# A change to a kernel

A Trainium2 kernel in raw Bass. Each change is traced through the code before it is run; then its result is given, and at the end why.

## The inputs

From the reference program:

~~~python
D_MODEL = 2048
BATCH = 1
SEQ = 256
DEPTH = 2
PE_DIM = 256
ATTN_HEADS = 8
ATTN_HEAD_DIM = 128
ATTN_WIDTH = ATTN_HEADS * ATTN_HEAD_DIM
MOBA_BLOCK = 256
MOBA_TOPK = 3
Q_CHUNK = 128
ROPE_DIM = ATTN_HEAD_DIM // 4
ROPE_THETA = 500000.0
SSD_WIDTH = D_MODEL - ATTN_WIDTH
SSD_HEAD_DIM = 64
SSD_HEADS = SSD_WIDTH // SSD_HEAD_DIM
SSD_GROUPS = 2
SSD_HEADS_PER_GROUP = SSD_HEADS // SSD_GROUPS
SSD_STATE = 128
SSD_CONV = 4
SSD_CHUNK = 256
SSD_CONV_DIM = SSD_WIDTH + 2 * SSD_GROUPS * SSD_STATE
MIX_WIDTH = ATTN_WIDTH + SSD_WIDTH
IN_PROJ_DIM = 3 * ATTN_WIDTH + SSD_WIDTH + SSD_CONV_DIM + SSD_HEADS
D_FF = 5632
FFN_CONV = 3
DEEPNORM_ALPHA = (2 * DEPTH) ** 0.25
DEEPNORM_BETA = (8 * DEPTH) ** -0.25
LN_EPS = 1e-5
RMS_EPS = 1e-6
kernel_name = "hybrid_moba_ssd_convffn_deepnorm"
~~~

The reference program's inputs, by name, type and shape:

~~~text
x: float32 [1, 256, 2048]
p: float32 [2, 1, 256, 256]
positions: int32 [1, 256]
w_in: float32 [2, 2048, 5648]
attn_norm_g: float32 [2, 1024]
ssd_conv_w: float32 [2, 4, 1536]
ssd_conv_b: float32 [2, 1536]
ssd_dt_bias: float32 [2, 16]
ssd_a_log: float32 [2, 16]
ssd_d: float32 [2, 16]
ssd_norm_g: float32 [2, 1024]
w_out: float32 [2, 2048, 2048]
ln1_g: float32 [2, 2048]
ln1_b: float32 [2, 2048]
w_up: float32 [2, 2048, 11264]
ffn_conv_w: float32 [2, 3, 11264]
ffn_conv_b: float32 [2, 11264]
w_down: float32 [2, 5632, 2048]
w_pe_gate: float32 [2, 2048, 2048]
w_pe_proj: float32 [2, 256, 2048]
ln2_g: float32 [2, 2048]
ln2_b: float32 [2, 2048]
~~~

## The kernel

This version passes the check below. Parts that the changes do not touch are left out, as marked.

~~~python
from contextlib import ExitStack
import numpy as np
import concourse.bass as bass
from concourse import mybir
F32 = mybir.dt.float32
F32R = mybir.dt.float32r
I32 = mybir.dt.int32
ACT = mybir.ActivationFunctionType
ALU = mybir.AluOpType
AX_X = mybir.AxisListType.X
P = 128
D_MODEL, SEQ, DEPTH, PE_DIM = 2048, 256, 2, 256
HALVES = SEQ // P
KT = D_MODEL // P
CHUNK = 512
CHUNKS = D_MODEL // CHUNK
HEADS, HD = 8, 128
ATTN_WIDTH = HEADS * HD
SSD_HEADS, SSD_HD, SSD_GROUPS = 16, 64, 2
XBC_TILES, X_TILES, Z_TILES = 12, 8, 8
# ... lines 21 to 24 left out
ALPHA = float((2 * DEPTH) ** 0.25)
LN_EPS, RMS_EPS = 1e-5, 1e-6
# ... lines 27 to 31 left out
U_QK = U_Z + Z_TILES
U_WS = U_QK + 16
# ... lines 34 to 41 left out
UNITS = U_DN2 + FF2 // 4 * CHUNKS
# ... lines 43 to 45 left out
G_QK = G_Z + Z_TILES
G_WS = G_QK + 8
# ... lines 48 to 56 left out
RAW, RING, BANKS = 2, 4, 4
AHEAD = RING - 1
WS_ORDER = [(0, 0), (1, 0), (0, 1), (1, 1), (2, 0), (2, 1), (3, 0), (3, 1)]
MIXES = 2 + HEADS // 2
assert UNITS % RING == 0 and GROUPS % BANKS == 0
C_XW, C_XB, C_SN, C_AN, C_D = 0, 48, 60, 68, 76
# ... lines 63 to 70 stand in the diff
    _part = float(np.floor(_rest / _bits) * _bits)
    TWO_PI_PARTS.append(_part)
    _rest -= _part
TWO_PI_PARTS.append(float(_rest))
ROUND = 1.5 * 2.0 ** 23
V_CHAIN = 1024
G_CHAIN = 256
def build(nc, x_tok, pT, pos, weights, wdt, cols, cols_in, rows, gb, consts, out):
    with ExitStack() as ctx:
        ctx.enter_context(nc.allow_non_contiguous_dma(reason="small parameter rows"))
        place = [(nc.sbuf_base + 31) // 32 * 32]
        def keep(name, shape, dt=F32):
            size = int(np.prod(shape[1:])) * 4
            t = nc.alloc_sbuf_tensor_at(name, shape, dt, offset=place[0])
            place[0] += (size + 31) // 32 * 32
            return t
        hT = keep("hT", [P, KT, 2 * SEQ], F32R)
        acc = keep("acc", [P, HALVES, D_MODEL])
        raw = [keep(f"raw{i}", [P, UNIT]) for i in range(RAW)]
        split = [keep(f"split{i}", [P, 2, UNIT], F32R) for i in range(RING)]
        cst = keep("cst", [P, CONSTS])
        col = keep("col", [P, COLS])
        col_in = keep("col_in", [P, 2 * KT])
        row = keep("row", [P, 32])
        cos = keep("cos", [P, HALVES, 32])
        sin = keep("sin", [P, HALVES, 32])
# ... lines 97 to 103 stand in the diff
        xpad = [keep(f"xpad{i}", [P, 3 + SEQ]) for i in range(2)]
        region = place[0]
        def at(name, kib, shape, dt=F32):
            off = region + int(kib * 1024)
            assert off + int(np.prod(shape[1:])) * 4 <= nc.sbuf_usable_end, name
            return nc.alloc_sbuf_tensor_at(name, shape, dt, offset=off)
        xbT = at("xbT", 0, [P, X_TILES, SEQ])
        bcT = at("bcT", 8, [P, 4, SEQ])
        zs = at("zs", 12, [P, Z_TILES, SEQ])
# ... lines 113 to 120 left out
        sq = [at(f"sq{i}", 65 + i, [P, SEQ]) for i in range(2)]
        rms_s = at("rms_s", 67, [P, SEQ])
        rope = xpad[0][:, 3:3 + SEQ].rearrange("p (a n) -> p a n", a=2)
        tmp = xpad[1][:, 3:3 + SEQ]
        conv = [at(f"conv{i}", 49 + i, [P, SEQ]) for i in range(2)]
        oT = at("oT", 0, [P, HEADS, SEQ])
# ... lines 127 to 144 left out
        gp = [ctx.enter_context(nc.psum_tensor(f"gp{i}", [P, 512], F32)) for i in range(BANKS)]
        xq = [ctx.enter_context(nc.psum_tensor(f"xq{i}", [P, 512], F32)) for i in range(4)]
        ident, ones, tri = cst[:, K_ID:K_ID + P], cst[:, K_ONE:K_ONE + P], cst[:, K_TRI:K_TRI + P]
        amask = cst[:, K_AMASK:K_AMASK + 384]
        smask = cst[:, K_SMASK:K_SMASK + 256]
        def sem(name):
            return ctx.enter_context(nc.semaphore(name))
        raw_in = [sem(f"raw_in{i}") for i in range(RAW)]
        x_in = [sem(f"x_in{c}") for c in range(CHUNKS)]
        pos_in, start_in, par_in, col_in_in, p_in, gb_in, gbl_in, out_in = (sem(n) for n in (
            "pos_in", "start_in", "par_in", "col_in_in", "p_in", "gb_in", "gbl_in", "out_in"))
# ... lines 156 to 162 stand in the diff
        da_ready, acs_mm, acs_ready, acsT_mm, acsT_ready = (sem(n) for n in (
            "da_ready", "acs_mm", "acs_ready", "acsT_mm", "acsT_ready"))
        xconv_done, xsilu_done, zsilu_done, cb_mm, cb_ready, xt_mm, xdt_ready = (sem(n) for n in (
            "xconv_done", "xsilu_done", "zsilu_done", "cb_mm", "cb_ready", "xt_mm", "xdt_ready"))
        row_mm, seg_done, segexp_done, m_done, y_mm, y_read = (sem(n) for n in (
# ... lines 168 to 174 stand in the diff
        prT_mm, prT_ready, o_mm, osq_done, orms_mm, on_done = (sem(n) for n in (
            "prT_mm", "prT_ready", "o_mm", "osq_done", "orms_mm", "on_done"))
        ln_norm, ln_mm, ln_aff, ln_res = (sem(n) for n in ("ln_norm", "ln_mm", "ln_aff", "ln_res"))
        p_hi, p_ready, gate_read = sem("p_hi"), sem("p_ready"), sem("gate_read")
        col_in_set = sem("col_in_set")
        half_done = sem("half_done")
        factors_ready, fin_norm, fin_done = sem("factors_ready"), sem("fin_norm"), sem("fin_done")
        conv_done, silu_done, prod_done, ffhi_done, ff_ready = (sem(n) for n in (
# ... lines 183 to 185 left out
        def _(sp):
# ... lines 187 to 203 left out
            sp.wait_ge(lo_done, DEPTH * UNITS - RAW + 1)
# ... lines 205 to 213 left out
        def _(pool):
# ... lines 215 to 218 left out
            with pool.Fori(0, DEPTH) as l:
                count = [0]
                def link(ins):
                    count[0] += 1
                    ins.then_inc(g_chain, 1)
                    pool.wait_ge(g_chain, G_CHAIN * l + count[0])
# ... lines 225 to 311 left out
        def _(act):
# ... lines 313 to 316 left out
            with act.Fori(0, DEPTH) as l:
                def hi(i, u=None, step=0):
                    more, more_raw = (0, 0) if u is None else (step * u, step // RAW * u)
                    act.wait_ge(raw_in[i % RAW], 16 * (UNITS // RAW * l + more_raw + i // RAW + 1))
                    act.wait_ge(unit_used, UNITS * l + more + i + 1)
                    s.activation(split[i % RING][:, 0, :], raw[i % RAW][:, :], ACT.Copy).then_inc(hi_done, 1)
# ... lines 323 to 333 left out
                for i in range(U_V + 2, U_XBC):
                    if i == U_V + 3:
                        act.wait_ge(ang_done, 1)
                        s.activation(sin[:, :, 0:16], angle[:, 0, :].rearrange("p (h f) -> p h f", f=16), ACT.Sin,
                                     scale=-1.0)
                        s.activation(sin[:, :, 16:32], angle[:, 0, :].rearrange("p (h f) -> p h f", f=16), ACT.Sin)
                        for part in range(2):
                            last = s.activation(cos[:, :, 16 * part:16 * part + 16],
                                                angle[:, 1, :].rearrange("p (h f) -> p h f", f=16), ACT.Sin)
                        last.then_inc(trig_done, 1)
                    if i == U_V + 5:
                        act.wait_ge(par_in, 48 * l + 48)
                        s.activation(wdt_s[:, :, 0:16], wdt_raw[:, :, :], ACT.Copy).then_inc(wdt_hi, 1)
                    hi(i + AHEAD)
                s.activation(row[:, 16:32], row[:, 16:32], ACT.Exp).then_inc(a_exp, 1)
                act.wait_ge(dt_pre, l + 1)
                s.activation(dtx[:, 2, :], dtx[:, 1, :], ACT.Exp, scale=-1.0).then_inc(dt_exp, 1)
# ... lines 351 to 355 left out
                for j in range(Z_TILES):
                    hi(U_Z + j + AHEAD)
                    act.wait_ge(gemm_evac, BANKS + GROUPS * l + G_Z + j + 1)
                    s.activation(zs[:, j, :], zs[:, j, :], ACT.Silu).then_inc(zsilu_done, 1)
                def y_square(j):
                    act.wait_ge(yg_done, X_TILES * l + j + 1)
# ... lines 362 to 371 stand in the diff
                    s.activation(dst[:, h0:h0 + 2, :], xq[3][:, :].rearrange("p (h t) -> p h t", h=2), ACT.Copy
                                 ).then_inc(qkT_ready, 1)
                for h in range(SSD_HEADS):
                    act.wait_ge(seg_done, SSD_HEADS * l + h + 1)
# ... lines 376 to 394 stand in the diff
                    t, st = sco[h % 2], stat[:, h % 2, :]
                    s.activation(t[:, 0:128], t[:, 0:128], ACT.Exp, bias=st[:, 0:1], accum_out=st[:, 2:3])
                    s.activation(t[:, 128:384], t[:, 128:384], ACT.Exp, bias=st[:, 1:2], accum_out=st[:, 3:4]
                                 ).then_inc(exp_done, 1)
                def head_prT(h):
                    act.wait_ge(prT_mm, HEADS * l + h + 1)
                    if h >= 2:
                        act.wait_ge(o_mm, HEADS * l + h - 1)
                    s.activation(prT[h % 2][:, :], xq[1][:, 0:384], ACT.Copy).then_inc(prT_ready, 1)
                def head_out(h):
                    act.wait_ge(o_mm, HEADS * l + h + 1)
                    if h >= 2:
                        act.wait_ge(orms_mm, HEADS * l + h - 1)
                    s.activation(oT[:, h, :], xq[2][:, 0:SEQ], ACT.Copy)
                    s.activation(sq[h % 2][:, :], xq[2][:, 0:SEQ], ACT.Square).then_inc(osq_done, 1)
                for h in range(HEADS):
# ... lines 411 to 416 stand in the diff
                    if h >= 2:
                        head_out(h - 2)
                    if h >= 1:
                        head_prT(h - 1)
                    if h == 5:
# ... lines 422 to 430 stand in the diff
                    act.wait_ge(gemm_evac, BANKS + GROUPS * l + g)
                    for half in range(HALVES):
                        s.activation(emb[:, half, c * CHUNK:(c + 1) * CHUNK], gp[(g + half) % BANKS][:, :], ACT.Copy
                                     ).then_inc(gemm_evac, 1)
                head_out(HEADS - 2)
                head_prT(HEADS - 1)
# ... lines 437 to 444 stand in the diff
                    mix_hi(kt, oT[:, kt:kt + 2, :], 2)
                hi(U_PA + 1 + AHEAD)
                for i in range(U_WA, U_PB - 1):
                    hi(i + AHEAD)
# ... lines 449 to 452 left out
                for i in range(U_PB + 4, U_UP1):
                    c, r = divmod(i - U_GATE, 4)
                    hi(i + AHEAD)
                    if r == 3:
                        act.wait_ge(unit_used, RING + UNITS * l + i + 1)
# ... lines 458 to 466 left out
                for first, tiles, u0, d0 in ((0, FF1, U_UP1, U_DN1), (FF1, FF2, U_UP2, U_DN2)):
# ... lines 468 to 470 left out
                    with act.Fori(0, tiles // 2 - 1) as u:
                        for b in range(2):
                            i = u0 + 2 + 2 * b
                            act.wait_ge(prod_done, FF_TILES * l + 2 * u + (first + b + 3))
                            s.activation(ffT[:, bass.ds(2 * u + b, 1), 0:SEQ].rearrange("p a n -> p (a n)"),
                                         prod[b][:, :], ACT.Copy).then_inc(ffhi_done, 1)
# ... lines 477 to 479 left out
                    last = tiles - 2
                    act.wait_ge(prod_done, FF_TILES * l + first + last + 3)
                    s.activation(ffT[:, last, 0:SEQ], prod[0][:, :], ACT.Copy).then_inc(ffhi_done, 1)
# ... lines 483 to 485 left out
                    act.wait_ge(prod_done, FF_TILES * l + first + last + 4)
                    s.activation(ffT[:, last + 1, 0:SEQ], prod[1][:, :], ACT.Copy).then_inc(ffhi_done, 1)
                    if first == 0:
# ... lines 489 to 491 left out
                        act.wait_ge(unit_used, RING + UNITS * l + U_UP2)
# ... lines 493 to 497 left out
            for half in range(HALVES):
                t = acc[:, half, 0:CHUNK]
                s.activation(t, t, ACT.Identity, scale=ln[:, half, 2:3], bias=ln[:, half, 3:4]).then_inc(fin_norm, 1)
        @block.vector
        def _(dve):
# ... lines 503 to 506 left out
            v.memset(ln[:, :, 2], 1.0)
            v.memset(ln[:, :, 3], 0.0)
            v.memset(col_in[:, KT:2 * KT], 0.0)
            v.memset(col_in[:, 0:KT], 1.0).then_inc(col_in_set, 1)
            start = [0]
            def first(ins):
                start[0] += 1
                ins.then_inc(v_chain, 1)
                dve.wait_ge(v_chain, start[0])
# ... lines 516 to 521 stand in the diff
            first(last)
            first(v.tensor_scalar(ang[:, 3, :], ang[:, 2, :], float(1 / (2 * np.pi)), None, ALU.mult))
            first(v.tensor_scalar(ang[:, 3, :], ang[:, 3, :], ROUND, None, ALU.add))
            first(v.tensor_scalar(ang[:, 3, :], ang[:, 3, :], ROUND, None, ALU.subtract))
            for part in TWO_PI_PARTS:
                first(v.scalar_tensor_tensor(ang[:, 2, :], ang[:, 3, :], -part, ang[:, 2, :], ALU.mult, ALU.add))
            PI = 3.1415925
            first(v.tensor_scalar(angle[:, 0, :], ang[:, 2, :], PI, -PI, ALU.min, ALU.max))
            first(v.tensor_scalar(ang[:, 2, :], ang[:, 2, :], float(np.pi / 2), None, ALU.add))
# ... lines 531 to 533 left out
            with dve.Fori(0, DEPTH) as l:
                count = [start[0]]
                def link(ins):
                    count[0] += 1
                    ins.then_inc(v_chain, 1)
                    dve.wait_ge(v_chain, V_CHAIN * l + count[0])
                def lo(i, u=None, step=0):
                    more = 0 if u is None else step * u
                    dve.wait_ge(hi_done, UNITS * l + more + i + 1)
                    v.tensor_tensor(split[i % RING][:, 1, :], raw[i % RAW][:, :],
                                    split[i % RING][:, 0, :].bitcast(F32), ALU.subtract).then_inc(lo_done, 1)
                def group(g, i, more=0):
                    dve.wait_ge(unit_used, UNITS * l + more + (RING + i + 1))
                    return gp[g % BANKS]
                def sum_parts(g, i, dst, more=0):
                    bank = group(g, i, more)
                    v.tensor_reduce(dst, bank[:, :].rearrange("p (a t) -> p t a", a=2), AX_X, ALU.add
                                    ).then_inc(gemm_evac, 1)
                def normalise(c):
                    for half in range(HALVES):
                        t = acc[:, half, c * CHUNK:(c + 1) * CHUNK]
                        last = v.tensor_scalar(t, t, ln[:, half, 2:3], ln[:, half, 3:4], ALU.mult, ALU.add)
                    last.then_inc(ln_norm, 1)
                def split_hT(n, unit):
                    for kt in range(KT):
                        dve.wait_ge(ln_aff, 2 * KT * l + KT * n + kt + 1)
                        link(v.tensor_copy(hT[:, kt, 0:SEQ], lnf[kt % 2][:, :]))
                        v.tensor_tensor(hT[:, kt, SEQ:2 * SEQ], lnf[kt % 2][:, :], hT[:, kt, 0:SEQ].bitcast(F32),
                                        ALU.subtract).then_inc(hT_ready, 1)
# ... lines 563 to 590 left out
                for half in range(HALVES):
                    t = dtx[:, 0, 16 * half:16 * half + 16]
                    last = v.tensor_tensor(t, t, row[:, 0:16], ALU.add)
# ... lines 594 to 610 left out
                def taps(xp, o, w, n, b):
                    link(v.tensor_scalar(o[:, :], xp[:, 3:3 + SEQ], w(n - 1), b, ALU.mult, ALU.add))
                    for k in range(n - 1):
                        last = v.scalar_tensor_tensor(o[:, :], xp[:, 4 - n + k:4 - n + k + SEQ], w(k), o[:, :],
# ... lines 615 to 618 left out
                for j in range(XBC_TILES):
# ... lines 620 to 624 left out
                    taps(xp, o, lambda k: col[:, C_XW + 4 * j + k:C_XW + 4 * j + k + 1], 4,
                         col[:, C_XB + j:C_XB + j + 1]).then_inc(xconv_done, 1)
                    if j == 3:
                        dve.wait_ge(acs_mm, l + 1)
                        v.tensor_copy(acs[:, :, :], xq[1][:, 0:32].rearrange("p (h n) -> p h n", h=2)
# ... lines 630 to 636 stand in the diff
                    if j in (1, 2):
                        dve.wait_ge(cb_mm, SSD_GROUPS * l + j)
                        v.tensor_copy(cb[:, j - 1, :], xq[j][:, 0:384]).then_inc(cb_ready, 1)
                    if 3 <= j < 7:
                        half, q = (j - 3) // 2, (j - 3) % 2
                        dve.wait_ge(xt_mm, 4 * l + j - 2)
                        bank = xq[3 if j % 2 else 0]
                        v.tensor_tensor(xdt[:, half, CHUNK * q:CHUNK * (q + 1)].rearrange("p (h d) -> p h d", d=SSD_HD),
                                        bank[:, :].rearrange("p (h d) -> p h d", d=SSD_HD),
                                        dtx[:, 10, 16 * half + 8 * q:16 * half + 8 * q + 8].unsqueeze(2)
                                        .to_broadcast([P, 8, SSD_HD]), ALU.mult).then_inc(xdt_ready, 1)
                    lo(U_Z + j + AHEAD)
                def qk_out(c):
                    for half in range(HALVES):
                        if c >= 2:
                            dve.wait_ge(qkT_mm, 8 * l + 2 * c - 2)
                        v.tensor_copy(qk_tok[c % 2][:, half, :], group(G_QK + 2 * c + half, U_QK + 4 * c + 3)[:, :]
                                      ).then_inc(gemm_evac, 1)
                def y_gate(j):
                    dve.wait_ge(y_mm, SSD_HEADS * l + 2 * j + 2)
                    v.scalar_tensor_tensor(tmp, xbT[:, j, :], col[:, C_D + j:C_D + j + 1], xq[1][:, 0:SEQ],
                                           ALU.mult, ALU.add).then_inc(y_read, 1)
# ... lines 659 to 677 stand in the diff
                    dve.wait_ge(row_mm, SSD_HEADS * l + h + 1)
                    if h >= 2:
                        dve.wait_ge(m_done, SSD_HEADS * l + h - 1)
                    v.scalar_tensor_tensor(seg[h % 2][:, 0:256], xq[0][:, 0:256], acs[:, 0, h:h + 1], smask[:, 0:256],
                                           ALU.subtract, ALU.add)
                    v.scalar_tensor_tensor(seg[h % 2][:, 256:384], xq[0][:, 128:256], acs[:, 1, h:h + 1],
                                           smask[:, 0:128], ALU.subtract, ALU.add).then_inc(seg_done, 1)
# ... lines 685 to 699 stand in the diff
                    if h == 0:
                        dve.wait_ge(m_done, SSD_HEADS * l + SSD_HEADS)
                    if h >= 2:
                        dve.wait_ge(prT_mm, HEADS * l + h - 1)
                    v.scalar_tensor_tensor(t[:, :], xq[0][:, 0:384], SCALE, amask, ALU.mult, ALU.add
                                           ).then_inc(sc_read, 1)
                    dve.wait_ge(sc_read, HEADS * l + h + 1)
                    v.tensor_reduce(st[:, 0:1], t[:, 0:128], AX_X, ALU.max, negate=True)
                    v.tensor_reduce(st[:, 1:2], t[:, 128:384], AX_X, ALU.max, negate=True).then_inc(max_done, 1)
                def head_probs(h):
                    t, st = sco[h % 2], stat[:, h % 2, :]
                    dve.wait_ge(exp_done, HEADS * l + h + 1)
                    link(v.reciprocal(st[:, 4:6], st[:, 2:4]))
                    v.tensor_scalar(t[:, 0:128], t[:, 0:128], st[:, 4:5], None, ALU.mult)
                    v.tensor_scalar(t[:, 128:384], t[:, 128:384], st[:, 5:6], None, ALU.mult).then_inc(prob_done, 1)
                def out_rows(g, i, c, half, keep_scale, more=0, dc=None):
                    bank = group(g, i, more)
                    t = (acc[:, half, c * CHUNK:(c + 1) * CHUNK] if dc is None
                         else acc[:, half, bass.ds(dc + c * CHUNK, CHUNK)])
                    if keep_scale:
                        v.scalar_tensor_tensor(t, t, ALPHA, bank[:, :], ALU.mult, ALU.add).then_inc(gemm_evac, 1)
                    else:
                        v.tensor_tensor(t, t, bank[:, :], ALU.add).then_inc(gemm_evac, 1)
                for h in range(HEADS):
                    if h == 3:
                        dve.wait_ge(ln_res, 1 + 4 * CHUNKS * l + 2 * CHUNKS)
                    if h in (3, 4, 6):
                        c = {3: 0, 4: 1, 6: 2}[h]
                        for half in range(HALVES):
# ... lines 729 to 753 stand in the diff
                lo(U_PA + 1 + AHEAD)
                def rows_and_stats(g, i, c, early=None):
                    if early:
                        dve.wait_ge(half_done, 2 * l + early)
                        t = acc[:, 0, c * CHUNK:(c + 1) * CHUNK]
                        v.tensor_tensor(t, t, gp[g % BANKS][:, :], ALU.add).then_inc(gemm_evac, 1)
# ... lines 760 to 766 left out
                    for half in range(HALVES):
                        dve.wait_ge(gemm_evac, BANKS + GROUPS * l + g + half + 1)
                        last = v.bn_stats(bn[:, half, 6 * c:6 * c + 6], acc[:, half, c * CHUNK:(c + 1) * CHUNK])
                    return last
                def norm_factors():
                    v.memset(ln[:, :, 5], 0.0)
                    for half in range(HALVES):
# ... lines 774 to 787 stand in the diff
                        dve.wait_ge(gemm_evac, BANKS + GROUPS * l + G_WA)
                    lo(U_WA + 2 * c + AHEAD)
                    if c:
                        rows_and_stats(G_WA + 2 * c - 2, U_WA + 2 * c - 1, c - 1)
                    lo(U_WA + 2 * c + 1 + AHEAD)
                link(rows_and_stats(G_WA + 6, U_WA + 7, 3, 1))
# ... lines 794 to 797 left out
                def gate_rows(c):
                    for half in range(HALVES):
# ... lines 800 to 806 left out
                        last = v.scalar_tensor_tensor(t, t, ALPHA, gated[half][:, :], ALU.mult, ALU.add)
# ... lines 808 to 815 left out
                for first_pair, tiles, u0, d0, gu, gd in ((0, FF1, U_UP1, U_DN1, G_UP1, G_DN1),
                                                          (FF1, FF2, U_UP2, U_DN2, G_UP2, G_DN2)):
                    with dve.Fori(0, tiles // 2) as u:
                        links = [count[0]]
                        def loop_link(ins):
                            links[0] += 1
                            ins.then_inc(v_chain, 1)
                            dve.wait_ge(v_chain, V_CHAIN * l + 8 * u + links[0])
# ... lines 824 to 868 left out
        def _(pe):
            t = nc.tensor
            def mm_(out_ap, lhsT, rhs, start, stop):
                return t.matmul(out_ap, lhsT, rhs, start=start, stop=stop, skip_group_check=True)
            pe.sem_inc(unit_used, RING)
            pe.wait_ge(start_in, 16)
            with pe.Fori(0, DEPTH) as l:
# ... lines 876 to 881 left out
                def last_unit(i, lhs, kts, g):
                    w = weights_of(i)
                    for half in range(HALVES):
                        bank = gp[(g + half) % BANKS]
                        for n, kt in enumerate(kts):
# ... lines 887 to 891 left out
                            ins = mm_(bank[:, :], a_lo, w_hi, False, n == len(kts) - 1)
# ... lines 893 to 895 left out
                def a_unit(i, lhs, kts, g, first, last, ready=None, u=None, step=0, more=0):
                    w = weights_of(i, u, step)
                    banks = [bank_free(g + half, more) if first else gp[(g + half) % BANKS]
                             for half in range(HALVES)]
                    for n, kt in enumerate(kts):
                        if ready is not None:
                            ready(kt)
                        w_hi, w_lo = (w[:, part, CHUNK * n:CHUNK * (n + 1)] for part in range(2))
                        for half in range(HALVES):
                            a_hi = lhs[:, kt, P * half:P * (half + 1)]
                            a_lo = lhs[:, kt, SEQ + P * half:SEQ + P * (half + 1)]
                            mm_(banks[half][:, :], a_hi, w_hi, first and n == 0, False)
                            mm_(banks[half][:, :], a_hi, w_lo, False, False)
                            ins = mm_(banks[half][:, :], a_lo, w_hi, False, last and n == len(kts) - 1)
                    ins.then_inc(unit_used, 1)
                def b_unit(i, g, u=None, step=0, more=0):
                    w = weights_of(i, u, step)
                    bank = bank_free(g, more)
                    for kt in range(KT):
                        mm_(bank[:, :], w[:, 0, P * kt:P * (kt + 1)], hT[:, kt, :], kt == 0, False)
                        ins = mm_(bank[:, 0:SEQ], w[:, 1, P * kt:P * (kt + 1)], hT[:, kt, 0:SEQ], False, kt == KT - 1)
                    ins.then_inc(unit_used, 1)
                def norm_transpose(n, kt):
# ... lines 919 to 922 left out
                    for half in range(HALVES):
                        ins = t.transpose(xq[kt % 4][:, P * half:P * (half + 1)],
# ... lines 925 to 939 left out
                for half in range(HALVES):
                    for kt in range(KT):
                        mm_(xq[0][:, 32 * half:32 * half + 32], hT[:, kt, P * half:P * (half + 1)], wdt_s[:, kt, :],
                            kt == 0, False)
                        ins = mm_(xq[0][:, 32 * half:32 * half + 16], hT[:, kt, SEQ + P * half:SEQ + P * (half + 1)],
                                  wdt_s[:, kt, 0:16], False, kt == KT - 1)
                ins.then_inc(dt_mm, 1)
                for j in range(XBC_TILES):
                    if j == 2:
# ... lines 949 to 952 left out
                        mm_(xq[1][:, 16:32], tri, da[1], False, True).then_inc(acs_mm, 1)
                    if j == 5:
                        pe.wait_ge(acs_ready, l + 1)
                        for half in range(HALVES):
                            ins = t.transpose(xq[2][0:16, P * half:P * (half + 1)], acs[:, half, :], ident)
                        ins.then_inc(acsT_mm, 1)
                    b_unit(U_XBC + j, G_XBC + j)
                for j in range(Z_TILES):
                    if j in (1, 2):
                        g = j - 1
                        if g == 0:
                            pe.wait_ge(xsilu_done, XBC_TILES * l + XBC_TILES)
                            pe.wait_ge(acsT_ready, l + 1)
                        mm_(xq[j][:, 0:256], bcT[:, g, 0:P], bcT[:, 2 + g, :], True, True)
                        mm_(xq[j][:, 256:384], bcT[:, g, P:SEQ], bcT[:, 2 + g, P:SEQ], True, True).then_inc(cb_mm, 1)
                    if 3 <= j < 7:
# ... lines 969 to 971 left out
                        for n in range(4):
                            ins = t.transpose(xq[3 if j % 2 else 0][:, P * n:P * (n + 1)], xbT[:, 4 * q + n, P * half:P * (half + 1)],
                                              ident)
                        ins.then_inc(xt_mm, 1)
                    b_unit(U_Z + j, G_Z + j)
                def decay_row(h):
                    if h:
# ... lines 979 to 985 stand in the diff
                        pe.wait_ge(cb_ready, SSD_GROUPS * l + 2)
                        pe.wait_ge(xdt_ready, 4 * l + 4)
                    elif h % 2 == 0:
                        pe.wait_ge(y_read, X_TILES * l + h // 2)
                    pe.wait_ge(m_done, SSD_HEADS * l + h + 1)
                    p0 = SSD_HD * (h % 2)
                    mm_(xq[1][p0:p0 + SSD_HD, 0:SEQ], xdt[:, 0, SSD_HD * h:SSD_HD * (h + 1)], mm[h % 2][:, 0:256],
# ... lines 993 to 1003 stand in the diff
                        pe.wait_ge(qkT_ready, 8 * l + 2 * c + b)
                    for n in range(2):
                        for half in range(HALVES):
                            ins = t.transpose(xq[3][:, SEQ * n + P * half:SEQ * n + P * (half + 1)],
                                              qk_tok[c % 2][:, half, HD * (2 * b + n):HD * (2 * b + n + 1)], ident)
                    ins.then_inc(qkT_mm, 1)
                for h in range(SSD_HEADS):
# ... lines 1011 to 1018 stand in the diff
                           h % 4 == 3)
                y_head(SSD_HEADS - 2)
                y_head(SSD_HEADS - 1)
                def scores(h):
                    if h == 0:
                        pe.wait_ge(seg_done, SSD_HEADS * l + SSD_HEADS)
                    else:
                        pe.wait_ge(sc_read, HEADS * l + h)
# ... lines 1027 to 1031 left out
                    mm_(xq[0][:, 128:384], qT[:, h, P:SEQ], kT[:, h, :], True, True).then_inc(sc_mm, 1)
                def prob_transposes(h):
                    if h:
                        pe.wait_ge(prT_ready, HEADS * l + h)
                    pe.wait_ge(prob_done, HEADS * l + h + 1)
                    for n in range(3):
                        ins = t.transpose(xq[1][:, P * n:P * (n + 1)], sco[h % 2][:, P * n:P * (n + 1)], ident)
                    ins.then_inc(prT_mm, 1)
                def values(h):
# ... lines 1041 to 1047 stand in the diff
                        ).then_inc(o_mm, 1)
                def out_sums(h):
# ... lines 1050 to 1056 stand in the diff
                    if h >= 1:
# ... lines 1058 to 1065 stand in the diff
                        out_sums(h - 3)
# ... lines 1067 to 1073 stand in the diff
                prob_transposes(HEADS - 1)
                out_sums(HEADS - 3)
                pe.wait_ge(p_ready, l + 1)
                embed(U_PA, G_PA)
                values(HEADS - 1)
# ... lines 1079 to 1084 stand in the diff
                for r in range(7):
                    a_unit(U_WA + r, hT, range(4 * (r % 2), 4 * (r % 2) + 4), G_WA + 2 * (r // 2), r % 2 == 0,
                           r % 2 == 1, pair_ready if r < 2 else None)
                last_unit(U_WA + 7, hT, range(4, 8), G_WA + 6)
                for n in range(2):
# ... lines 1090 to 1096 left out
                for first, tiles, u0, d0, gu, gd in ((0, FF1, U_UP1, U_DN1, G_UP1, G_DN1),
# ... lines 1098 to 1101 left out
                    def down(i, c, r, deep, u=None, ready=False):
                        kts = range(4 * r, 4 * r + 4)
                        more, gmore = (0, 0) if u is None else (12, 4 * u)
                        if ready:
                            pe.wait_ge(ff_ready, FF_TILES * l + first + 4 * r + 4)
# ... lines 1107 to 1126 left out
def kernel(**inputs):
# ... lines 1128 to 1167 left out
        c[:, C_FB:COLS] = a["ffn_conv_b"][l].reshape(2, FF_TILES, P).transpose(2, 1, 0).reshape(P, -1)
        rows[l, :, 0:16] = a["ssd_dt_bias"][l]
        rows[l, :, 16:32] = a["ssd_a_log"][l]
    consts = np.zeros((P, CONSTS), np.float32)
# ... lines 1172 to 1177 stand in the diff
    consts[:, K_AMASK:K_AMASK + P] = query_key
    consts[:, K_AMASK + 2 * P:K_AMASK + 3 * P] = query_key
    consts[:, K_SMASK:K_SMASK + P] = query_key.T
    consts[:, K_FREQ:K_FREQ + 16] = np.float32(1.0) / (np.float32(500000.0) ** (np.arange(0, 32, 2, dtype=np.float32)
# ... lines 1182 to 1209 left out
~~~

## The check

Each version is built for the chip and then run in the instruction-level simulator with its race detector on. The run must end, and the outputs must be finite and agree with the reference within bounds. A version can fail by a data race, a semaphore race, a deadlock, NaN or inf, wrong values, a read of memory that it has not written, or a refusal by the build. The simulator fills memory that was never written with NaN and refuses most reads of bytes that still belong to an earlier tile.

## Change 1, to the kernel above

~~~diff
--- before.py
+++ after.py
@@ -63,8 +63,8 @@
 C_L1G, C_L1B = 84, 100
 C_FW, C_FB = 116, 116 + 3 * 2 * FF_TILES
 COLS = C_FB + 2 * FF_TILES
-K_ID, K_ONE, K_TRI, K_AMASK, K_SMASK, K_FREQ = 0, 128, 256, 384, 768, 1024
-CONSTS = 1040
+K_ID, K_ONE, K_TRI, K_AMASK, K_SMASK, K_FREQ, K_COL = 0, 128, 256, 384, 768, 1024, 1040
+CONSTS = 1043
 TWO_PI_PARTS = []
 _rest = 2 * np.pi
 for _bits in (2 ** -2, 2 ** -9, 2 ** -15, 2 ** -21):
@@ -97,7 +97,8 @@
         dtx = keep("dtx", [P, 12, 32])
         angle = dtx[:, 8:10, :]
         acs = keep("acs", [P, HALVES, 16])
-        acsT = keep("acsT", [16, SEQ])
+        acsT = keep("acsT", [48, SEQ], F32R)
+        pick = keep("pick", [48, 16], F32R)
         stat = keep("stat", [P, 2, 8])
         bn = keep("bn", [P, HALVES, 6 * CHUNKS])
         ln = keep("ln", [P, HALVES, 6])
@@ -156,7 +157,7 @@
         hi_done, lo_done, unit_used = sem("hi_done"), sem("lo_done"), sem("unit_used")
         gemm_evac = sem("gemm_evac")
         hT_ready, mixhi_done, mix_ready = sem("hT_ready"), sem("mixhi_done"), sem("mix_ready")
-        v_chain, a_chain, g_chain = sem("v_chain"), sem("a_chain"), sem("g_chain")
+        v_chain, g_chain = sem("v_chain"), sem("g_chain")
         ang_done, trig_done = sem("ang_done"), sem("trig_done")
         wdt_hi, wdt_ready, dt_mm, dt_pre, dt_exp, a_exp = (sem(n) for n in (
             "wdt_hi", "wdt_ready", "dt_mm", "dt_pre", "dt_exp", "a_exp"))
@@ -168,7 +169,7 @@
             "row_mm", "seg_done", "segexp_done", "m_done", "y_mm", "y_read"))
         yg_done, ysq_done, yrms_mm, yrms_read, yn_done = (sem(n) for n in (
             "yg_done", "ysq_done", "yrms_mm", "yrms_read", "yn_done"))
-        orms_read, root_done = sem("orms_read"), sem("root_done")
+        orms_read, root_done, spread_mm = sem("orms_read"), sem("root_done"), sem("spread_mm")
         rope_done, qkT_mm, qkT_ready = sem("rope_done"), sem("qkT_mm"), sem("qkT_ready")
         sc_mm, sc_read, max_done, exp_done, prob_done = (sem(n) for n in (
             "sc_mm", "sc_read", "max_done", "exp_done", "prob_done"))
@@ -362,10 +363,8 @@
                     if j >= 2:
                         act.wait_ge(yrms_mm, X_TILES * l + j - 1)
                     s.activation(sq[j % 2][:, :], zs[:, j, :], ACT.Square).then_inc(ysq_done, 1)
-                def inverse_root(n):
-                    s.activation(tmp, rms_s[:, :], ACT.Ln).then_inc(a_chain, 1)
-                    act.wait_ge(a_chain, 3 * l + n + 1)
-                    s.activation(tmp, tmp, ACT.Exp, scale=-0.5).then_inc(root_done, 1)
+                def mix_hi(kt, src, tiles=4):
+                    s.activation(hT[:, kt:kt + tiles, 0:SEQ], src, ACT.Copy).then_inc(mixhi_done, 1)
                 def qkT_evac(c, b):
                     act.wait_ge(qkT_mm, 8 * l + 2 * c + b + 1)
                     dst, h0 = (kT if c % 2 else qT), 4 * (c // 2) + 2 * b
@@ -376,19 +375,15 @@
                     s.activation(seg[h % 2][:, :], seg[h % 2][:, :], ACT.Exp).then_inc(segexp_done, 1)
                     if h >= 3 and h % 2:
                         y_square(h // 2 - 1)
-                    if h == 11:
-                        act.wait_ge(yrms_read, SSD_GROUPS * l + 1)
-                        inverse_root(0)
                     if h == 10:
                         act.wait_ge(ln_res, 1 + 4 * CHUNKS * l + 2 * CHUNKS)
                     if h >= 6 and h % 4 >= 2:
                         qkT_evac((h - 6) // 4, h % 4 - 2)
                     hi(U_QK + h + AHEAD)
-                def mix_hi(kt, src, tiles=4):
-                    s.activation(hT[:, kt:kt + tiles, 0:SEQ], src, ACT.Copy).then_inc(mixhi_done, 1)
-                act.wait_ge(yn_done, X_TILES * l + 4)
-                act.wait_ge(unit_used, RING + UNITS * l + U_WS)
-                mix_hi(8, zs[:, 0:4, :])
+                    if h == SSD_HEADS - 1:
+                        act.wait_ge(unit_used, RING + UNITS * l + U_WS - 1)
+                        act.wait_ge(yn_done, X_TILES * l + 4)
+                        mix_hi(8, zs[:, 0:4, :])
                 y_square(X_TILES - 1)
                 def head_exp(h):
                     act.wait_ge(max_done, HEADS * l + h + 1)
@@ -411,6 +406,7 @@
                     head_exp(h)
                     if h == 1:
                         act.wait_ge(yn_done, X_TILES * l + 8)
+                        act.wait_ge(unit_used, RING + UNITS * l + U_WS)
                         mix_hi(12, zs[:, 4:8, :])
                     if h in (1, 2):
                         qkT_evac(3, h - 1)
@@ -422,9 +418,6 @@
                         act.wait_ge(p_in, 16 * l + 16)
                         s.activation(p_s[:, :, 0:SEQ], p_raw[:, :, :], ACT.Copy).then_inc(p_hi, 1)
                     hi(U_WS + h + AHEAD)
-                    if h == 0:
-                        act.wait_ge(yrms_read, SSD_GROUPS * l + 2)
-                        inverse_root(1)
                 def emb_evac(c):
                     unit, g = (U_PA + c, G_PA + 2 * c) if c < 2 else (U_PB + c - 2, G_PB + 2 * c - 4)
                     act.wait_ge(unit_used, RING + UNITS * l + unit + 1)
@@ -437,8 +430,6 @@
                 hi(U_PA + AHEAD)
                 head_out(HEADS - 1)
                 emb_evac(0)
-                act.wait_ge(orms_read, l + 1)
-                inverse_root(2)
                 emb_evac(1)
                 for kt in range(0, HEADS, 2):
                     act.wait_ge(on_done, HEADS * l + kt + 2)
@@ -516,6 +507,10 @@
             dve.wait_ge(pos_in, 16)
             first(v.tensor_copy(ang[:, 5, 0:2], posi[:, :]))
             dve.wait_ge(start_in, 16)
+            v.memset(acsT[:, :].bitcast(I32), 0)
+            first(v.memset(pick[:, :].bitcast(I32), 0))
+            for p0 in (0, 32):
+                v.tensor_copy(pick[p0:p0 + 16, :], ident[p0:p0 + 16, p0:p0 + 16])
             for half in range(HALVES):
                 last = v.tensor_scalar(ang[:, 2, half * 16:half * 16 + 16], cst[:, K_FREQ:K_FREQ + 16],
                                        ang[:, 5, half:half + 1], None, ALU.mult)
@@ -630,7 +625,9 @@
                                       ).then_inc(acs_ready, 1)
                     if j == 6:
                         dve.wait_ge(acsT_mm, l + 1)
-                        v.tensor_copy(acsT[:, :], xq[2][0:16, 0:SEQ]).then_inc(acsT_ready, 1)
+                        link(v.tensor_copy(acsT[0:16, :], xq[2][0:16, 0:SEQ]))
+                        v.tensor_tensor(acsT[32:48, :], xq[2][0:16, 0:SEQ], acsT[0:16, :].bitcast(F32), ALU.subtract
+                                        ).then_inc(acsT_ready, 1)
                     lo(U_XBC + j + AHEAD)
                 for j in range(Z_TILES):
                     sum_parts(G_Z + j, U_Z + j, zs[:, j, :])
@@ -659,19 +656,33 @@
                     dve.wait_ge(y_read, X_TILES * l + j + 1)
                     dve.wait_ge(zsilu_done, Z_TILES * l + j + 1)
                     v.tensor_tensor(zs[:, j, :], zs[:, j, :], tmp, ALU.mult).then_inc(yg_done, 1)
-                def inverse_root(n):
-                    dve.wait_ge(root_done, 3 * l + n + 1)
-                    link(v.scalar_tensor_tensor(rms_s[:, :], rms_s[:, :], -0.5, tmp, ALU.mult, ALU.mult))
-                    link(v.tensor_tensor(rms_s[:, :], rms_s[:, :], tmp, ALU.mult))
-                    link(v.scalar_tensor_tensor(rms_s[:, :], rms_s[:, :], 1.5, tmp, ALU.add, ALU.mult))
+                def inverse_root():
+                    link(v.tensor_scalar(ln[:, :, 5].bitcast(I32), ln[:, :, 4].bitcast(I32), 1, None,
+                                         ALU.arith_shift_right))
+                    link(v.tensor_scalar(ln[:, :, 2].bitcast(I32), ln[:, :, 5].bitcast(I32), -1.0, float(0x5f3759df),
+                                         ALU.mult, ALU.add))
+                    for _ in range(3):
+                        link(v.scalar_tensor_tensor(ln[:, :, 5], ln[:, :, 2], -0.5, ln[:, :, 4], ALU.mult, ALU.mult))
+                        link(v.tensor_tensor(ln[:, :, 5], ln[:, :, 5], ln[:, :, 2], ALU.mult))
+                        link(v.scalar_tensor_tensor(ln[:, :, 2], ln[:, :, 5], 1.5, ln[:, :, 2], ALU.add, ALU.mult))
+                def mean_square(bank, width):
+                    return v.tensor_scalar(ln[:, :, 4], bank[:, SEQ:SEQ + HALVES], 1.0 / width, RMS_EPS,
+                                           ALU.mult, ALU.add)
+                def root_diagonal():
+                    inverse_root()
+                    for half in range(HALVES):
+                        last = v.tensor_scalar(rms_s[:, P * half:P * (half + 1)], ident, ln[:, half, 2:3], None, ALU.mult)
+                    last.then_inc(root_done, 1)
+                def y_root(g):
+                    dve.wait_ge(yrms_mm, X_TILES * l + 4 * g + 4)
+                    mean_square(xq[2], 512).then_inc(yrms_read, 1)
+                    dve.wait_ge(yrms_read, SSD_GROUPS * l + g + 1)
+                    root_diagonal()
                 def y_norm(g):
-                    dve.wait_ge(yrms_mm, X_TILES * l + 4 * g + 4)
-                    v.tensor_scalar(rms_s[:, :], xq[2][:, 0:SEQ], 1.0 / 512, RMS_EPS, ALU.mult, ALU.add
-                                    ).then_inc(yrms_read, 1)
-                    inverse_root(g)
+                    dve.wait_ge(spread_mm, 3 * l + g + 1)
                     for j in range(4 * g, 4 * g + 4):
-                        v.scalar_tensor_tensor(zs[:, j, :], zs[:, j, :], col[:, C_SN + j:C_SN + j + 1], rms_s[:, :],
-                                               ALU.mult, ALU.mult).then_inc(yn_done, 1)
+                        v.scalar_tensor_tensor(zs[:, j, :], zs[:, j, :], col[:, C_SN + j:C_SN + j + 1],
+                                               xq[2][:, 0:SEQ], ALU.mult, ALU.mult).then_inc(yn_done, 1)
                 for h in range(SSD_HEADS):
                     if h and h % 4 == 0:
                         qk_out(h // 4 - 1)
@@ -685,15 +696,17 @@
                     if h >= 3 and h % 2:
                         y_gate(h // 2 - 1)
                     if h == 11:
+                        y_root(0)
+                    if h == 12:
                         y_norm(0)
                     lo(U_QK + h + AHEAD)
-                qk_out(3)
                 def mix_lo(kt, src, m, tiles=4):
                     dve.wait_ge(mixhi_done, MIXES * l + m + 1)
                     v.tensor_tensor(hT[:, kt:kt + tiles, SEQ:2 * SEQ], src, hT[:, kt:kt + tiles, 0:SEQ]
                                     .bitcast(F32), ALU.subtract).then_inc(mix_ready, 1)
+                mix_lo(8, zs[:, 0:4, :], 0)
                 y_gate(X_TILES - 1)
-                mix_lo(8, zs[:, 0:4, :], 0)
+                qk_out(3)
                 def head_scores(h):
                     t, st = sco[h % 2], stat[:, h % 2, :]
                     dve.wait_ge(sc_mm, HEADS * l + h + 1)
@@ -729,25 +742,28 @@
                             out_rows(G_WS + 2 * c + half, U_WS + h - 1, c, half, True)
                     head_scores(h)
                     if h == 1:
+                        y_norm(1)
+                    head_probs(h)
+                    if h == 0:
+                        y_root(1)
+                    if h == 1:
                         mix_lo(12, zs[:, 4:8, :], 1)
-                    head_probs(h)
                     if h == 6:
                         dve.wait_ge(p_hi, l + 1)
                         v.tensor_tensor(p_s[:, :, SEQ:2 * SEQ], p_raw[:, :, :], p_s[:, :, 0:SEQ].bitcast(F32),
                                         ALU.subtract).then_inc(p_ready, 1)
                     lo(U_WS + h + AHEAD)
-                    if h == 0:
-                        y_norm(1)
                 for half in range(HALVES):
                     out_rows(G_WS + 6 + half, U_WS + 7, 3, half, True)
                 lo(U_PA + AHEAD)
                 dve.wait_ge(orms_mm, HEADS * l + HEADS)
-                v.tensor_scalar(rms_s[:, :], xq[3][:, 0:SEQ], 1.0 / ATTN_WIDTH, RMS_EPS, ALU.mult, ALU.add
-                                ).then_inc(orms_read, 1)
-                inverse_root(2)
+                mean_square(xq[3], ATTN_WIDTH).then_inc(orms_read, 1)
+                dve.wait_ge(orms_read, l + 1)
+                root_diagonal()
+                dve.wait_ge(spread_mm, 3 * l + 3)
                 for h in range(HEADS):
-                    v.scalar_tensor_tensor(oT[:, h, :], oT[:, h, :], col[:, C_AN + h:C_AN + h + 1], rms_s[:, :],
-                                           ALU.mult, ALU.mult).then_inc(on_done, 1)
+                    v.scalar_tensor_tensor(oT[:, h, :], oT[:, h, :], col[:, C_AN + h:C_AN + h + 1],
+                                           xq[3][:, 0:SEQ], ALU.mult, ALU.mult).then_inc(on_done, 1)
                     if h >= 3 and h % 2:
                         mix_lo(h - 3, oT[:, h - 3:h - 1, :], 2 + h // 2 - 1, 2)
                 mix_lo(HEADS - 2, oT[:, HEADS - 2:HEADS, :], MIXES - 1, 2)
@@ -774,14 +790,7 @@
                         last = v.bn_aggr(ln[:, half, 0:2], bn[:, half, :])
                     link(last)
                     link(v.tensor_scalar(ln[:, :, 4], ln[:, :, 1], LN_EPS, None, ALU.add))
-                    link(v.tensor_scalar(ln[:, :, 5].bitcast(I32), ln[:, :, 4].bitcast(I32), 1, None,
-                                         ALU.arith_shift_right))
-                    link(v.tensor_scalar(ln[:, :, 2].bitcast(I32), ln[:, :, 5].bitcast(I32), -1.0, float(0x5f3759df),
-                                         ALU.mult, ALU.add))
-                    for _ in range(3):
-                        link(v.scalar_tensor_tensor(ln[:, :, 5], ln[:, :, 2], -0.5, ln[:, :, 4], ALU.mult, ALU.mult))
-                        link(v.tensor_tensor(ln[:, :, 5], ln[:, :, 5], ln[:, :, 2], ALU.mult))
-                        link(v.scalar_tensor_tensor(ln[:, :, 2], ln[:, :, 5], 1.5, ln[:, :, 2], ALU.add, ALU.mult))
+                    inverse_root()
                     link(v.scalar_tensor_tensor(ln[:, :, 3], ln[:, :, 0], -1.0, ln[:, :, 2], ALU.mult, ALU.mult))
                 for c in range(CHUNKS):
                     if c == 0:
@@ -979,7 +988,7 @@
                         pe.wait_ge(seg_done, SSD_HEADS * l + h)
                     else:
                         pe.wait_ge(xdt_ready, 4 * l + 4)
-                    mm_(xq[0][:, 0:SEQ], ident[0:16, h:h + 1].to_broadcast([16, P]), acsT[:, :], True, True
+                    mm_(xq[0][:, 0:SEQ], pick[:, h:h + 1].to_broadcast([48, P]), acsT[:, :], True, True
                         ).then_inc(row_mm, 1)
                 def y_head(h):
                     if h == 0:
@@ -993,11 +1002,20 @@
                         True, False)
                     mm_(xq[1][p0:p0 + SSD_HD, P:SEQ], xdt[:, 1, SSD_HD * h:SSD_HD * (h + 1)], mm[h % 2][:, 256:384],
                         False, True).then_inc(y_mm, 1)
+                def token_sums(bank, squares, start, stop):
+                    for half in range(HALVES):
+                        one_column = cst[:, K_COL + 1 - half:K_COL + 3 - half]
+                        ins = mm_(bank[:, SEQ:SEQ + 2], squares[:, P * half:P * (half + 1)], one_column,
+                                  start and half == 0, stop and half == 1)
+                    return ins
                 def y_sums(j):
                     if j == 4:
-                        pe.wait_ge(yrms_read, SSD_GROUPS * l + 1)
+                        pe.wait_ge(yn_done, X_TILES * l + 4)
                     pe.wait_ge(ysq_done, X_TILES * l + j + 1)
-                    mm_(xq[2][:, 0:SEQ], ones, sq[j % 2][:, :], j % 4 == 0, j % 4 == 3).then_inc(yrms_mm, 1)
+                    token_sums(xq[2], sq[j % 2], j % 4 == 0, j % 4 == 3).then_inc(yrms_mm, 1)
+                def spread(bank, n):
+                    pe.wait_ge(root_done, 3 * l + n + 1)
+                    mm_(bank[:, 0:SEQ], ones, rms_s[:, :], True, True).then_inc(spread_mm, 1)
                 def qk_transposes(c, b):
                     pe.wait_ge(rope_done, 8 * l + 2 * c + 2)
                     if c or b:
@@ -1011,8 +1029,12 @@
                     if h >= 2:
                         y_head(h - 2)
                     decay_row(h)
-                    if h >= 4 and h % 2 == 0:
+                    if h in (4, 6, 8, 10):
                         y_sums(h // 2 - 2)
+                    if h == 12:
+                        spread(xq[2], 0)
+                    if h in (13, 14):
+                        y_sums(h - 9)
                     if h >= 6 and h % 4 >= 2:
                         qk_transposes((h - 6) // 4, h % 4 - 2)
                     a_unit(U_QK + h, hT, range(4 * (h % 4), 4 * (h % 4) + 4), G_QK + 2 * (h // 4), h % 4 == 0,
@@ -1041,7 +1063,7 @@
                     if h:
                         pe.wait_ge(osq_done, HEADS * l + h)
                     else:
-                        pe.wait_ge(yrms_read, SSD_GROUPS * l + 2)
+                        pe.wait_ge(yn_done, X_TILES * l + 8)
                     pe.wait_ge(prT_ready, HEADS * l + h + 1)
                     mm_(xq[2][:, 0:SEQ], v_tok[:, 0, HD * h:HD * (h + 1)], prT[h % 2][:, 0:256], True, False)
                     mm_(xq[2][:, P:SEQ], v_tok[:, 1, HD * h:HD * (h + 1)], prT[h % 2][:, 256:384], False, True
@@ -1050,7 +1072,11 @@
                     if h == 0:
                         pe.wait_ge(qkT_ready, 8 * l + 8)
                     pe.wait_ge(osq_done, HEADS * l + h + 1)
-                    mm_(xq[3][:, 0:SEQ], ones, sq[h % 2][:, :], h == 0, h == HEADS - 1).then_inc(orms_mm, 1)
+                    token_sums(xq[3], sq[h % 2], h == 0, h == HEADS - 1).then_inc(orms_mm, 1)
+                def last_y_sums(kt):
+                    if kt == 10:
+                        y_sums(X_TILES - 2)
+                        y_sums(X_TILES - 1)
                 for h in range(HEADS):
                     if h >= 2:
                         values(h - 2)
@@ -1058,8 +1084,7 @@
                         prob_transposes(h - 1)
                     scores(h)
                     if h == 1:
-                        y_sums(X_TILES - 2)
-                        y_sums(X_TILES - 1)
+                        spread(xq[2], 1)
                     if h in (1, 2):
                         qk_transposes(3, h - 1)
                     if h >= 3:
@@ -1067,7 +1092,8 @@
                     c, part = WS_ORDER[h]
                     if h in (0, 2):
                         pe.wait_ge(mix_ready, MIXES * l + part + 1)
-                    a_unit(U_WS + h, hT, range(8 + 4 * part, 12 + 4 * part), G_WS + 2 * c, part == 0, part == 1)
+                    a_unit(U_WS + h, hT, range(8 + 4 * part, 12 + 4 * part), G_WS + 2 * c, part == 0, part == 1,
+                           last_y_sums if h == 0 else None)
                 def embed(i, g):
                     a_unit(i, p_s, range(2), g, True, True)
                 values(HEADS - 2)
@@ -1079,6 +1105,7 @@
                 out_sums(HEADS - 2)
                 out_sums(HEADS - 1)
                 embed(U_PA + 1, G_PA + 2)
+                spread(xq[3], 2)
                 def pair_ready(kt):
                     if kt % 2 == 0:
                         pe.wait_ge(mix_ready, MIXES * l + 3 + kt // 2)
@@ -1172,6 +1199,7 @@
     i = np.arange(P)
     consts[:, K_ID:K_ID + P] = np.eye(P)
     consts[:, K_ONE:K_ONE + P] = 1.0
+    consts[:, K_COL + 1] = 1.0
     consts[:, K_TRI:K_TRI + P] = i[:, None] <= i[None, :]
     hidden = np.float32(-3e38)
     query_key = np.where(i[None, :] <= i[:, None], np.float32(0), hidden)
~~~

### Trace

1. Hunks in order.
 - K_COL=1040, CONSTS=1043.
 - `acsT` becomes [48, SEQ] F32R; `pick` [48,16] F32R is new.
 - `a_chain` goes, `spread_mm` comes.
 - ACT: the Ln/Exp `inverse_root` and its waits go; `mix_hi(8)` moves into h=15, and `mix_hi(12)` gains a `unit_used` wait.
 - DVE prologue: memsets of `acsT` and `pick`, identity copies.
 - DVE: hi/lo split of `acsT`; Newton root in `ln` columns 2, 4, 5; `root_diagonal` into `rms_s`; `y_root`/`y_norm` split; norms read xq[2]/xq[3].
 - DVE: `qk_out(3)`, `mix_lo` and `y_gate(7)` reordered; `norm_factors` calls the shared root.
 - PE: `decay_row` with K=48, `token_sums` into columns 256:258, `spread` into 0:256, moved `y_sums`, waits on `yn_done`.
 - Host: one at column 1041.

2. Space. `cst` grows from 4160 to 4172 bytes, padded to 4192; `pick` adds 64. `acsT` stays 1024 bytes per partition. Growth is 96 bytes. The `at` offsets and limit are partly left out, so no total can be formed.

3. Are all 48 rows of the decay matmul written? `v.memset(acsT...)` and `v.memset(pick...)` zero rows 0..47. The copies put `ident[0:16,0:16]` and `ident[32:48,32:48]`, both identities, in rows 0..15 and 32..47. Rows 16..31 stay 0 in both. The copies follow `dve.wait_ge(start_in, 16)` and the `first` wait on the pick memset; later DVE increments cover them before PE's first `decay_row`. The product is hi[h,t]+lo[h,t], the right acs row.

4. Split at j==6: `link(...)` waits for the hi copy before `tensor_tensor(acsT[32:48], xq[2][0:16], acsT[0:16]...)` reads it. Inputs are one PSUM and one SBUF operand, so neither the two-PSUM fault nor the two-quadrant hang in the Trainium skill's VectorE page arises. Output starts at partition 32. PE waits `acsT_ready` in Z j=1. Whether the builder objects to an F32R operand zeroed through an I32 view is not shown; the Trainium skill does not say.

5. `token_sums`: half 0 uses columns 1041:1043 = [1,0]; half 1 uses 1040:1042 = [0,1]. Column 1042 is the last of 1043, and the host zeros the rest. With lhsT = squares[:,128·half:], output partition t gets the token sum in column 256+half. `start` is set only at half 0 of the group's first tile; that clears both columns' bits, and half 1 adds to them.

6. Can another `start` in xq[2] clear an open group? By the PSUM page of the Trainium skill it clears the whole bank's bits. y_sums 0..3 run at h=4,6,8,10; spread 0 at h=12; y_sums 4,5 at h=13,14; y_sums 6,7 inside WS unit 0 at kt 10; spread 1 at WS h=1; `values(0)` at h=2. Groups never overlap. In xq[3], `qk_transposes(3,*)` finish at h=1,2 before `out_sums(0)` at h=3; spread 2 follows `out_sums(7)`. Clean.

7. Bank collisions between PE and DVE. `mean_square(xq[2])` increments `yrms_read`; DVE waits for it, then reaches `root_done`, on which `spread` waits. `y_norm(0)` reads after `spread_mm` 3l+1; `y_sums(4)` waits `yn_done` 8l+4. `y_norm(1)` reads after 3l+2; `values(0)` waits 8l+8. For xq[3], `spread` waits 3l+3; the reads end with `on_done`, and WA's kt=6 waits `mix_ready` 6l+6, after all of them, before later transposes write xq[3].

8. Spread value: `rms_s[k,128·half+t]` = ident·r_half[k]; ones-transposed times that gives r for token t on every partition. Root arithmetic: column 4 holds mean square plus eps, and columns 5 and 2 follow the same shift, magic constant and three steps as before. Each dependent step is linked, including the final one before the pointer-scalar read.

9. Does `ln[:, :, 2]` still hold LayerNorm factors that somebody needs at h=11? `normalise` on DVE precedes hT and therefore every QK unit; ACT's final read follows the last `norm_factors`, which rewrites columns 2 to 5. No printed reader lies between. Left-out Pool lines cannot be checked for it.

10. `rms_s` reuse: y_root(1) follows y_norm(0), which waited spread 1 of the layer; the third diagonal follows y_norm(1); the next layer follows spread 3. The `sq` slots: y_square(6) waits `yrms_mm` 5 (h=13), y_square(7) waits 6 (h=14). head_out(0) waits o_mm(0), behind y_sums(7) on PE.

11. Does early `mix_hi(8)` overwrite hT still in use? It waits RING+UNITS·l+U_WS-1, which means QK units 0..14 are complete. Unit 14 reads kts 8..11 and unit 15 reads 12..15, while mix 0 writes 8..11. `mix_hi(12)` waits RING+UNITS·l+U_WS, unit 15 included. WS waits mix_ready 6l+1 at h=0 and 6l+2 at h=2. Exact in both places.

12. Deadlock, first root. PE h=10 y_sums(3) needs ysq 4, from ACT h=9 and DVE h=9. DVE h=11 y_root waits yrms_mm 4, available. PE h=12 waits `seg_done` 12, issued before y_root in DVE h=11, then root_done. DVE h=12 qk_out(2) needs unit 11, already issued; y_norm then gets its spread. PE h=13 y_sums(4) needs yn 4 and ysq 5, both from earlier trips.

13. Deadlock, turn of the loops. ACT h=15 waits for unit 14 and yn 4, neither needing later ACT work. DVE mix_lo(8) gets mixhi 6l+1, then y_gate(7) gets y_mm 16 from PE's two tail heads. ACT y_square(7) follows, then PE's y_sums(7) inside WS unit 0. That PE wait comes after `scores(0)`, so DVE head_scores(0) and ACT head_exp(0) proceed. y_root(1) needs yrms_mm 8 and comes after head_probs(0). PE h=1 spread follows scores(1); DVE head_scores(1) precedes y_norm(1), so ACT head_exp(1) and its yn 8 wait are served.

14. Tail: embed(U_PA+1) precedes spread 2, so emb_evac(1) has its unit. Its wait on `orms_read` went, but unit PA+1 comes after out_sums(7) on PE, and the first gemm_evac wait covers DVE's last WS rows. `a_chain` had three increments per layer, all in the removed function. DVE links rise by 25 per layer against V_CHAIN=1024; the padding at layer end is left out, and `count` is generated.

15. Weighing: no fault appears in the printed lines. The riskiest new access is `mix_hi(8)` writing hT tiles 8..11 beside unit 15; the `unit_used` wait together with unit 15's range 12..15 closes it. Next is the reuse of xq[2] between spread and sums, closed by `yn_done`. Residual risk lies in left-out `ln` readers and a builder rule on F32R. The forecast is a pass.

Verdict before the run: it passes the check (chance of passing: 82 in 100).

### Result

The version passed the check.

## Why change 1 passed

A near version failed with a data race:

~~~text
PsumBankConflict: PSUM bank conflict (core 0): PE WRITE(xq0) and the earlier PE WRITE(xq0) both use PSUM bank 4, partitions 0-31, and nothing orders them: the earlier instruction is PE instruction #954 and engine PE is only synchronized with PE instructions through #921. PSUM collision: two Tensor Engine matmuls from different row tiles (stationary operands at SBUF partitions 0 and 32, tiling mode 32x128) write the same PSUM bank quadrant (partitions 0-127 and 0-127) without ordering. The PE array runs different row tiles of one tiling mode concurrently; on trn2 this is NRT error 1004 (PSUM_COLLISION) at 4 or more fp32 columns per matmul and silently wrong sums at 1-2 columns.
[cut]
~~~

From that version to this one:

~~~diff
--- before.py
+++ after.py
@@ -64,6 +64,6 @@
 C_FW, C_FB = 116, 116 + 3 * 2 * FF_TILES
 COLS = C_FB + 2 * FF_TILES
-K_ID, K_ONE, K_TRI, K_AMASK, K_SMASK, K_FREQ = 0, 128, 256, 384, 768, 1024
-CONSTS = 1040
+K_ID, K_ONE, K_TRI, K_AMASK, K_SMASK, K_FREQ, K_COL = 0, 128, 256, 384, 768, 1024, 1040
+CONSTS = 1043
 TWO_PI_PARTS = []
 _rest = 2 * np.pi
@@ -508,4 +508,6 @@
             first(v.tensor_copy(ang[:, 5, 0:2], posi[:, :]))
             dve.wait_ge(start_in, 16)
+            v.memset(acsT[:, :].bitcast(I32), 0)
+            first(v.memset(pick[:, :].bitcast(I32), 0))
             for p0 in (0, 32):
                 v.tensor_copy(pick[p0:p0 + 16, :], ident[p0:p0 + 16, p0:p0 + 16])
@@ -987,8 +989,6 @@
                     else:
                         pe.wait_ge(xdt_ready, 4 * l + 4)
-                    for p0 in (0, 32):
-                        head = pick[p0:p0 + 16, h:h + 1].to_broadcast([16, P])
-                        ins = mm_(xq[0][:, 0:SEQ], head, acsT[p0:p0 + 16, :], p0 == 0, p0 == 32)
-                    ins.then_inc(row_mm, 1)
+                    mm_(xq[0][:, 0:SEQ], pick[:, h:h + 1].to_broadcast([48, P]), acsT[:, :], True, True
+                        ).then_inc(row_mm, 1)
                 def y_head(h):
                     if h == 0:
@@ -1005,6 +1005,7 @@
                 def token_sums(bank, squares, start, stop):
                     for half in range(HALVES):
-                        ins = mm_(bank[:, SEQ + half:SEQ + half + 1], squares[:, P * half:P * (half + 1)], ones[:, 0:1],
-                                  start, stop)
+                        one_column = cst[:, K_COL + 1 - half:K_COL + 3 - half]
+                        ins = mm_(bank[:, SEQ:SEQ + 2], squares[:, P * half:P * (half + 1)], one_column,
+                                  start and half == 0, stop and half == 1)
                     return ins
                 def y_sums(j):
@@ -1199,4 +1200,5 @@
     consts[:, K_ID:K_ID + P] = np.eye(P)
     consts[:, K_ONE:K_ONE + P] = 1.0
+    consts[:, K_COL + 1] = 1.0
     consts[:, K_TRI:K_TRI + P] = i[:, None] <= i[None, :]
     hidden = np.float32(-3e38)
~~~

The easiest place to break is `decay_row`, which must add the high and low parts of `acsT` in xq0.

The near version did it with two matmuls whose stationary operands `pick[p0:p0 + 16, ...]` started at partitions 0 and 32, both accumulating into `xq[0][:, 0:SEQ]`. The message names exactly that: PE writes to xq0, row tiles 0 and 32, tiling mode 32x128, nothing ordering them. Its lines are the only printed xq0 pair that fits.

The deciding rule is in the message and in the skill pages on PSUM and TensorE: different row tiles of one tiling mode run concurrently and may not write one bank quadrant together. Queue order does not help. The skill page reports error 1004 at 4 or more columns; here there are 256.

The passing version issues one matmul over `pick[:, h:h + 1].to_broadcast([48, P])` and `acsT[:, :]`, so both parts are contracted inside one instruction starting at partition 0. That spans rows 16 to 31, which nobody computes; `v.memset(acsT[:, :].bitcast(I32), 0)` and the same for `pick` make them zero instead of unwritten NaN.

The near `token_sums` also passed `start` to both halves, so the second would clear the first column's bits. The next tile would then overwrite that column's first partial sum instead of adding to it. This was not run to an effect; `start and half == 0` removes it.

On a chip. No chip run of this version is shown, and a pass in the simulator leaves that open.

The trace in hindsight. The forecast was right. Step 3 decided it, with a gap: it shows rows 0 to 47 written and the product correct, but never asks whether the high and low parts fall in different row tiles writing xq0. Step 7 looks only at PE against DVE. Steps 5 and 6 close the start flags in the sums. The recount gives 25 more links: 24 from three roots of 11 instead of 3, plus one for `acsT`. The pass settles the doubt on the I32 view in step 4, which the build accepted, and in the simulator the left-out `ln` readers in step 9; step 2 had no space total, and the build accepted it. Step 14 rested on left-out chain padding.

To carry over. When a matmul's operand is split into parts at partitions 0 and 32, check whether separate matmuls from those row tiles write one PSUM bank quadrant. If one taller matmul replaces them, check that every row between the parts is written in both operands.
